# A change to a kernel

A Trainium2 kernel in raw Bass. Each change is traced through the code before it is run; then its result is given, and at the end why.

## The inputs

From the reference program:

~~~python
D_MODEL = 1024
BATCH = 1
SEQ = 512
DEPTH = 1
HEAD_DIM = 64
N_ATTN_HEADS = 8
N_KV_GROUPS = 2
HEADS_PER_GROUP = N_ATTN_HEADS // N_KV_GROUPS
ATTN_WIDTH = N_ATTN_HEADS * HEAD_DIM
CONV_WIDTH = D_MODEL - ATTN_WIDTH
KV_WIDTH = N_KV_GROUPS * HEAD_DIM
N_BRANCH = 3
CMP_BLOCK = 32
CMP_STRIDE = 16
CMP_HIDDEN = 4 * HEAD_DIM
SEL_BLOCK = 64
SEL_TOPK = 16
WINDOW = 512
Q_BLOCK = 128
CONV_K = 3
D_FF = 4 * D_MODEL
IN_WIDTH = ATTN_WIDTH + 6 * KV_WIDTH + N_BRANCH * N_ATTN_HEADS + 3 * CONV_WIDTH
EPS = 1e-6
NEG = -1e30
FORCE_BONUS = 1e4
CHUNK = 64
N_MOD = 6
M_HEADS = 4
M_QK_DIM = 128
M_V_DIM = 256
M_QK_WIDTH = M_HEADS * M_QK_DIM
M_V_WIDTH = M_HEADS * M_V_DIM
CONV_WIDTH_2 = 4
A_HEADS = 8
Q_LORA = 384
KV_LORA = 256
QK_NOPE = 128
QK_ROPE = 64
V_HEAD = 128
A_V_WIDTH = A_HEADS * V_HEAD
ROPE_THETA = 10000.0
N_BRANCHES = 2
IN_SIZES = (M_QK_WIDTH, M_QK_WIDTH, M_V_WIDTH, M_V_WIDTH, M_HEADS, M_HEADS,
            Q_LORA, KV_LORA, QK_ROPE, N_BRANCHES * D_MODEL)
def setup_inputs(seed=0):
    out = dict(first_inputs(seed))
    for name, value in second_inputs(seed + 1).items():
        if name != "x":
            out[name + "_2"] = value
    return out
def setup_inputs(seed=0):
    import zlib
    import numpy as np
    out = dict(_drawn_inputs(seed))
    spreads = {}
    factors = {'g_q': 7.37,
     'g_k': 8.0,
     'b_cmp1': 8.0,
     'b_cmp2': 7.417,
     'g_out': 3.832,
     'g_ffn_norm': 3.667,
     'mod_b_2': 4.92,
     'norm1_g_2': 8.0,
     'conv_w_2': 2.841,
     'conv_b_2': 200.0,
     'igate_b_2': 200.0,
     'fgate_b_2': 7.639,
     'q_norm_g_2': 8.0,
     'kv_norm_g_2': 8.0,
     'w_uq_2': 4.741,
     'norm2_g_2': 7.352,
     'b_group_2': 7.872,
     'b_router_2': 26.764,
     'final_norm_g_2': 21.048}
    for name, (base, spread) in spreads.items():
        noise = np.random.default_rng([zlib.crc32(name.encode()), seed]).standard_normal(out[name].shape)
        drawn = base * np.exp(spread * noise) if base else spread * noise
        out[name] = __import__('jax').numpy.asarray(drawn.astype(out[name].dtype))
    for name, factor in factors.items():
        out[name] = (out[name] * factor).astype(out[name].dtype)
    return out
~~~

## The kernel

This version passes the check below. Parts that the changes do not touch are left out, as marked.

~~~python
from contextlib import ExitStack
import concourse.bass as bass
import numpy as np
from concourse import mybir
F32 = mybir.dt.float32
F32R = mybir.dt.float32r
I32 = mybir.dt.int32
ALU = mybir.AluOpType
ACT = mybir.ActivationFunctionType
AX = mybir.AxisListType
P = 128
T = 512
D = 1024
NT = T // P
KT = D // P
# ... lines 16 to 33 left out
MV = 256
AH = 8
# ... lines 36 to 46 left out
def mixer_pieces():
    return ([("om", j) for j in range(2)] + [("qk", j) for j in range(4)] + [("om", j) for j in (2, 3)] + [("vm", j) for j in range(4)]
            + [("c3", j) for j in range(3)]
            + [(n, j) for j in range(4) for n in ("gm", "bm")]
            + [("qn", 0), ("qn", 1), ("qr",), ("va",), ("kn",)]
# ... lines 52 to 77 left out
CON = columns([("ident", P), ("tri", P), ("one", 1), ("mhalf", 1)])
# ... lines 79 to 82 left out
def plan_groups():
# ... lines 84 to 95 left out
    for n in range(12):
        g += [(w, i, "v") for w, i in CMP_STEPS.get(4 * n - CMP_LAG, ())]
        i, k = divmod(n, 6)
        g += [(("hc", "cg", "bg")[k // 2], 2 * i + k % 2, "a" if k < 2 else "v")]
    g += [("csq", 0, "v")]
# ... lines 101 to 118 left out
    g += [("h2", i, "va"[i // NT]) for i in range(2 * NT)]
# ... lines 120 to 127 left out
    g += [("vm", t, "a") for t in range(8)]
# ... lines 129 to 141 left out
    g += [("va", i, "a") for i in range(6)]
    g += [("qrT", t, "v") for t in range(NT)]
    g += [("kn", h, "a") for h in range(AH)]
    g += [("va", i, "a") for i in (6, 7)]
    g += [("yaT", i, "v") for i in range(6)]
    g += [("ga", 0, "a"), ("yaT", 6, "v"), ("yaT", 7, "v"), ("ga", 1, "a")]
# ... lines 148 to 161 left out
ATTENTION_BANKS = ("qr", "down", "om", "vm", "wout")
def bank_plan():
    where, before, last, ring = [], [], {}, 0
# ... lines 165 to 175 left out
def last_groups():
    out = {}
    for p in first_pieces() + ffn_pieces() + [("mod", m) for m in range(MOD_PIECES)] + mixer_pieces():
# ... lines 179 to 191 left out
        elif k in ("om", "vm", "wout"):
            half, part = divmod(p[1], 2)
            out[p] = GIDX[k, 4 * half + (NT - 1 if part else 0)]
        elif k == "down":
            half, part = divmod(p[2], 2)
# ... lines 197 to 203 left out
        elif k in ("qr", "kn", "va"):
# ... lines 205 to 212 left out
def build(nc, x, wp, par_d, con_d, smw_d, bias_d, par2_d, smw2_d, tab2_d, tab3_d, wexp, out):
    with ExitStack() as ctx:
        def sb(name, n, dt=F32):
            return ctx.enter_context(nc.sbuf_tensor(name, [P, n], dt))
        sems = {}
        def S(name):
            if name not in sems:
                sems[name] = ctx.enter_context(nc.semaphore(name))
            return sems[name]
# ... lines 222 to 227 left out
        with ExitStack() as early:
            third = early.enter_context(nc.sbuf_tensor("third", [P, 2 * PIECE], F32R))
            early.enter_context(nc.sbuf_tensor("below_keys", [P, 12416 - 2 * PIECE], F32))
            keys = early.enter_context(nc.sbuf_tensor("keys", [P, 4096], F32R))
        with ExitStack() as late:
            late.enter_context(nc.sbuf_tensor("below_route", [P, 13824], F32))
            route = late.enter_context(nc.sbuf_tensor("route", [P, 258], F32R))
        arena = sb("arena", 18560)
        with ExitStack() as dense:
            def part(name, n, dt=F32R):
                return dense.enter_context(nc.sbuf_tensor(name, [P, n], dt))
# ... lines 239 to 253 left out
        one = cols(con, CON, "one")
# ... lines 255 to 297 left out
        Yhv, Ylv = (t[:, :].rearrange("p (k n) -> p k n", k=KT) for t in (Yh, Yl))
# ... lines 299 to 335 left out
        nm, emn, den, rr = small(16), small(16), small(16), small(16)
# ... lines 337 to 343 left out
        rsum2, nmax2, rinv = small(16), small(2), small(16)
# ... lines 345 to 351 left out
        PT2 = AR(15360, 1024).rearrange("p (r n) -> p r n", r=2)
# ... lines 353 to 356 left out
        vm = Xv
# ... lines 358 to 369 left out
        PT3 = AR(16384, 1024).rearrange("p (r n) -> p r n", r=2)
        qrr = AR(15360, 2048).rearrange("p (t n) -> p t n", t=NT)
        ya = AR(17408, 1024)
        va = Xv
        Ch, Cl = Yhv, Ylv
# ... lines 375 to 439 left out
        OB = ctx.enter_context(nc.psum_tensor("OB", [P, 512], F32))
# ... lines 441 to 444 left out
        def wait_group(eng, what, i):
            eng.wait_ge(S("group_filled"), GIDX[what, i] + 1)
            return BANKS[WHERE[GIDX[what, i]]]
        def free_group(ins, what, i):
            ins.then_inc(S("bank_freed_" + GROUPS[GIDX[what, i]][2]), 1)
# ... lines 450 to 475 left out
        aunits = [(q, h) for q in range(NT) for h in range(AH)]
# ... lines 477 to 484 left out
        YB = [PB[1], OB]
# ... lines 486 to 493 left out
        def SPsq(f):
            return AR(10368 + 512 * f, 512) if f < 3 else SP[:, 0, :]
        block = ctx.enter_context(nc.Block())
        @block.sync
        def _(sp):
# ... lines 499 to 510 left out
            for n, p in enumerate(ORDER):
# ... lines 512 to 519 left out
                if p == ("ga", 2):
                    sp.wait_ge(S("scores_ready"), A0 + len(aunits))
                    sp.wait_ge(S("score_biased"), A0 + len(aunits))
# ... lines 523 to 537 left out
                if p == ("vm", 0):
# ... lines 539 to 545 left out
                if p == ("va",):
# ... lines 547 to 549 left out
                if p == ("wout", 0):
                    sp.wait_ge(S("values_summed"), A0 + len(aunits))
# ... lines 552 to 617 left out
        def _(pool):
            c = [0]
            def own(ins):
                c[0] += 1
                ins.then_inc(S("pool_step"), 1)
                pool.wait_ge(S("pool_step"), c[0])
            def low(p):
# ... lines 625 to 628 left out
                for q in range(4):
# ... lines 630 to 632 left out
                    ins = pool.tensor_tensor(low_[:, part], whole[:, part], high[:, part], ALU.subtract)
                    if s == 0 and q < 3:
                        ins.then_inc(S("first_low"), 1)
                ins.then_inc(S("low_split"), 1)
            def rstd_of(dst, tmp, src, n, width):
                own(pool.tensor_scalar(tmp, src, 1.0 / width, EPS, ALU.mult, ALU.add))
                return pool.tensor_tensor(dst, tmp, mhalf.to_broadcast([P, n]), ALU.pow)
            def first_parts(s):
                high, low_ = split_pair(s)
                return raw_slot(sp_list[s])[0], high.bitcast(F32), low_
            sp_list = split_pieces()
            pool.wait_ge(S("con_loaded"), 16)
            for t in range(NT):
                pool.wait_ge(S("x_squared"), t + 1)
                rstd_of(rstd[:, t:t + 1], ms[:, t:t + 1], ss[:, t:t + 1], 1, D).then_inc(S("x_rstd"), 1)
            for n, p in enumerate(sp_list[:5]):
                low(p)
                if n == 2:
                    pool.wait_ge(S("smh_done"), 1)
                    pool.tensor_tensor(sml[:, 0:SMW["_"][1]], smw, smh[:, 0:SMW["_"][1]].bitcast(F32), ALU.subtract).then_inc(S("sml_done"), 1)
            pool.wait_ge(S("ss_k"), 1)
            rstd_of(rqk[:, 0:16], msqk[:, 0:16], ssqk[:, 0:16], 16, HD).then_inc(S("heads_rstd"), 1)
            low(sp_list[6])
            for j in range(2):
                pool.wait_ge(S("ss_q"), j + 1)
                rq, mq, sq = (t[:, 16:48].rearrange("p (t c) -> p t c", t=NT)[:, :, 4 * j:4 * j + 4] for t in (rqk, msqk, ssqk))
                own(pool.tensor_scalar(mq, sq, 1.0 / HD, EPS, ALU.mult, ALU.add))
                pool.tensor_tensor(rq, mq, mhalf.unsqueeze(2).to_broadcast([P, NT, 4]), ALU.pow).then_inc(S("heads_rstd"), 1)
            for p in sp_list[8:11]:
                low(p)
            pool.wait_ge(S("ss_kc"), 1)
            own(pool.tensor_scalar(msk[0:32, :], ssk[0:32, :], 1.0 / HD, EPS, ALU.mult, ALU.add))
# ... lines 665 to 670 stand in the diff
            pool.wait_ge(S("ss_attn"), 1)
            rstd_of(rqk[:, 0:4], msqk[:, 0:4], ssqk[:, 0:4], NT, 512).then_inc(S("heads_rstd"), 1)
            for p in sp_list[17:20]:
                low(p)
            for p in sp_list[20:23]:
                low(p)
            pool.wait_ge(S("ss_x"), 1)
            pool.wait_ge(S("ss_last"), 1)
            rstd_of(rstd, ms, ss, NT, D).then_inc(S("rstd_x"), 1)
            NB1 = len(first_pieces()) + len(ffn_pieces())
            for p in sp_list[23:NB1]:
                low(p)
            om_whole, om_high, om_low = first_parts(NB1)
            for t in range(NT):
                if t == 0:
                    pool.wait_ge(S("high_split"), NB1 + 1)
                    wait_raw(pool, sp_list[NB1])
                for q in ((0, 1), (2,), (3,), ())[t]:
                    part = slice(q * (PIECE // 4), (q + 1) * (PIECE // 4))
                    ins = pool.tensor_tensor(om_low[:, part], om_whole[:, part], om_high[:, part], ALU.subtract)
                    if q == 3:
                        ins.then_inc(S("low_split"), 1)
                if t < NT - 1:
                    pool.wait_ge(S("ss_x"), t + 2)
                else:
                    pool.wait_ge(S("ss_last"), 2)
                rstd_of(rstd2[:, t:t + 1], ms2[:, t:t + 1], ss2[:, t:t + 1], 1, D).then_inc(S("rstd_x"), 1)
            pool.wait_ge(S("smh_done"), 2)
            pool.tensor_tensor(sml[:, 0:SMW2["gr"][0]], smw2[:, 0:SMW2["gr"][0]], smh[:, 0:SMW2["gr"][0]].bitcast(F32), ALU.subtract).then_inc(S("sml_done"), 1)
            NC3 = NB1 + 15
            for p in sp_list[NB1 + 1:NC3]:
# ... lines 702 to 721 left out
            pool.sem_inc(S("over_stored"), 1)
# ... lines 723 to 733 left out
            with pool.Fori(0, OVER // WS) as i:
                for v in range(WS):
                    with pool.If(WS * i + v < blocks):
# ... lines 737 to 741 left out
                        pool.sem_inc(S("gather_turn"), 1)
                        gather(v, idxc[0:BS, v:v + 1])
                        pool.wait_ge(S("y_copied"), b + 1)
                        pool.sem_inc(S("gather_turn"), 1)
                        scatter(v % 2, idxp[:, v:v + 1])
                        pool.wait_ge(S(f"y_stored{v % 2}"), 16 * (NE // 2) + 32 * i + 16 * (v // 2) + 16)
                        pool.sem_inc(S("over_stored"), 1)
# ... lines 749 to 755 left out
        def _(act):
            c = [0]
            def own(ins):
                c[0] += 1
                ins.then_inc(S("act_step"), 1)
                act.wait_ge(S("act_step"), c[0])
# ... lines 762 to 778 left out
            def tile_high(i):
                t, half = divmod(i, 2)
# ... lines 781 to 845 left out
            for t in range(len(units) + 3):
# ... lines 847 to 870 left out
                if t in (52, 54, 56, 58):
                    f = (t - 52) // 2
                    wait_freed(act, "bg", 3)
                    if f < 3:
                        act.activation(SPsq(f), conv[:, f, :], ACT.Square).then_inc(S("conv_sq"), 1)
                    act.activation(Yhv[:, 4 + f, :], conv[:, f, :], ACT.Copy, scale=cols(par, PAR, "g_out")[:, 4 + f:5 + f]).then_inc(S("conv_high"), 1)
            act.wait_ge(S("probs_transposed"), len(units) - 1)
            act.activation(SPsq(3), conv[:, 3, :], ACT.Square).then_inc(S("conv_sq"), 1)
            high(16)
            act.wait_ge(S("attn_sum"), NT * 2)
            transposed_high("aT", 4, Yhv, cols(par, PAR, "g_out"))
# ... lines 882 to 890 left out
            for r in range(FQ):
                for j in range(4):
                    high(s)
                    s += 1
                    for f in range(2):
# ... lines 896 to 903 left out
                        act.activation(Yhv[:, 2 * j + f, :], frelu[:, i % 2, :], ACT.Square).then_inc(S("ffn_high"), 1)
# ... lines 905 to 969 left out
            for j in range(4):
# ... lines 971 to 973 left out
                for t in range(NT if j % 2 else 0):
                    b = wait_group(act, "vm", 4 * half + t)
                    free_group(act.activation(vm[:, t, half * 512:(half + 1) * 512], b[:, :], ACT.Copy), "vm", 4 * half + t)
# ... lines 977 to 982 left out
            def mixed_high(f):
                b = wait_group(act, "yT", f)
                act.activation(Yhv[:, f, :], b[:, :], ACT.Copy, scale=0.5).then_inc(S("yT_high"), 1)
            for t in range(len(munits) + 3):
# ... lines 987 to 994 left out
                if t % 3 == 2 and t < 18:
                    i = t // 3
                    j, tp = divmod(i, 2)
# ... lines 998 to 1032 left out
            def value_rows(i):
                b = wait_group(act, "va", i)
                free_group(act.activation(va[:, i // 2, (i % 2) * 512:(i % 2 + 1) * 512], b[:, :], ACT.Copy), "va", i)
# ... lines 1036 to 1044 left out
            def aunit(u):
                q, h = aunits[u]
# ... lines 1047 to 1050 left out
            def attended_high(q):
                for i in range(2):
                    b = wait_group(act, "yaT", 2 * q + i)
                    act.activation(Yhv[:, 4 * i:4 * i + 4, q * P:(q + 1) * P], b[:, :].rearrange("p (f n) -> p f n", f=4), ACT.Copy).then_inc(S("yaT_high"), 1)
            for t in range(len(aunits) + 4):
# ... lines 1056 to 1058 left out
                if t < len(aunits):
                    aunit(t)
                if t >= 11 and (t - 11) % 8 == 0 and t < len(aunits):
# ... lines 1062 to 1088 left out
            def turned(n):
                t, half = divmod(n, 2)
# ... lines 1091 to 1140 left out
        def _(dve):
            c = [0]
            def own(ins):
                c[0] += 1
                ins.then_inc(S("dve_step"), 1)
                dve.wait_ge(S("dve_step"), c[0])
# ... lines 1147 to 1150 left out
            def transposed_low(what, n, dst, high, scale):
                for f in range(n):
                    b = wait_group(dve, what, f)
                    dve.wait_ge(S(what + "_high"), f + 1)
                    free_group(dve.scalar_tensor_tensor(dst[:, f, :], b[:, :], scale[:, f:f + 1], high[:, f, :].bitcast(F32),
                                                        ALU.mult, ALU.subtract), what, f)
            def low(s):
# ... lines 1158 to 1161 left out
                for q in range(4):
# ... lines 1163 to 1165 left out
                    ins = dve.tensor_tensor(low_[:, part], whole[:, part], high[:, part], ALU.subtract)
# ... lines 1167 to 1176 left out
            def tile_low(t):
                for i in (2 * t, 2 * t + 1):
                    dve.wait_ge(S("h0_high"), i + 1)
                    fs, ts = slice(4 * (i % 2), 4 * (i % 2) + 4), slice(t * P, (t + 1) * P)
                    dve.tensor_tensor(Hlv[:, fs, ts], h_scaled[:, i], Hhv[:, fs, ts].bitcast(F32), ALU.subtract).then_inc(S("h0_low"), 1)
# ... lines 1182 to 1216 left out
            for cc in range(2):
                ins = dve.tensor_tensor(Yl[:, 0:1984].rearrange("p (c k g i) -> p c k g i", c=2, k=16, g=2)[:, cc],
                                        AR(14464, 1984).rearrange("p (c g k i) -> p c k g i", c=2, g=2, k=16)[:, cc],
                                        Yh[:, 2048:4032].bitcast(F32).rearrange("p (c k g i) -> p c k g i", c=2, k=16, g=2)[:, cc], ALU.subtract)
# ... lines 1221 to 1238 left out
            def keys_low(c4):
                b = wait_group(dve, "kT", c4)
                dve.wait_ge(S("heads_high"), c4 + 1)
                free_group(dve.scalar_tensor_tensor(kTl[:, c4, :], b[:, :], gk[:, 1 + c4 // 2:2 + c4 // 2], kTh[:, c4, :].bitcast(F32),
                                                    ALU.mult, ALU.subtract), "kT", c4)
            def queries_low(h):
# ... lines 1245 to 1247 left out
                free_group(dve.scalar_tensor_tensor(q, b[64:P, :], gq[64:P, :], q.bitcast(F32), ALU.mult, ALU.subtract), "qT", h)
# ... lines 1249 to 1289 left out
            def cmp_step(t):
# ... lines 1291 to 1318 left out
                if t == 5:
                    b = wait_group(dve, "cmpkT", 0)
                    dve.wait_ge(S("heads_high"), 4 + NH + 1)
                    free_group(dve.scalar_tensor_tensor(kcTl, b[:, 0:64].rearrange("p (g i) -> p g i", g=2), gk[:, 0:1], kcTh.bitcast(F32),
                                                        ALU.mult, ALU.subtract), "cmpkT", 0)
                if t == 8:
# ... lines 1325 to 1330 left out
                    dve.tensor_tensor(svr, svr, cmaxn.unsqueeze(2).to_broadcast([P, 32, 32]), ALU.subtract).then_inc(S("cmp_shifted"), 1)
# ... lines 1332 to 1368 left out
                dve.tensor_copy(PTs[:, u % 2, 0:nk], PB[u % 2][:, 0:nk]).then_inc(S("pt_copied"), 1)
            def weighted(v):
                ty, q = divmod(v, NT)
# ... lines 1372 to 1376 left out
                ins = dve.tensor_tensor(otmp.rearrange("p (h d) -> p h d", h=8), OB[:, :].rearrange("p (h d) -> p h d", h=8),
# ... lines 1378 to 1387 left out
            def conv_group(g):
                i, k = divmod(g, 6)
# ... lines 1390 to 1406 left out
            def conv_low(f):
                dve.wait_ge(S("conv_high"), f + 1)
                dve.scalar_tensor_tensor(Ylv[:, 4 + f, :], conv[:, f, :], go[:, 4 + f:5 + f], Yhv[:, 4 + f, :].bitcast(F32),
                                         ALU.mult, ALU.subtract).then_inc(S("conv_low"), 1)
            for t in range(len(units) + 3):
# ... lines 1412 to 1425 left out
                if t == len(units) + 1:
                    b = wait_group(dve, "csq", 0)
                    free_group(dve.tensor_copy(ssqk[:, 4:8], b[:, 0:4]), "csq", 0)
# ... lines 1429 to 1438 left out
            transposed_low("aT", 4, Ylv, Yhv, go)
# ... lines 1440 to 1465 left out
            for r in range(FQ):
                for j in range(4):
                    if m < MOD_PIECES:
                        mod_part(m)
                    for f in range(2):
# ... lines 1471 to 1474 left out
                        dve.tensor_tensor(Ylv[:, 2 * j + f, :], fsq[:, i % 2, :], Yhv[:, 2 * j + f, :].bitcast(F32), ALU.subtract).then_inc(S("ffn_sq"), 1)
# ... lines 1476 to 1512 left out
            def half_low(half, t):
                dve.wait_ge(S("h2_high"), NT * half + t + 1)
                fs, ts = slice(4 * half, 4 * half + 4), slice(t * P, (t + 1) * P)
                dve.tensor_tensor(Hlv[:, fs, ts], htmp[:, t % 2, :].rearrange("p (f n) -> p f n", f=4), Hhv[:, fs, ts].bitcast(F32),
                                  ALU.subtract).then_inc(S("h2_low"), 1)
# ... lines 1518 to 1563 left out
            dve.tensor_tensor(lf, lf, flog, ALU.subtract).then_inc(S("lf_ready"), 1)
# ... lines 1565 to 1571 left out
            dve.tensor_tensor(cc_, ifr[:, :, 0:4], Bc, ALU.subtract).then_inc(S("c_ready"), 1)
# ... lines 1573 to 1576 left out
            dve.wait_ge(S("tables_loaded"), TABLES["causal"])
            dve.wait_ge(S("ogate_done"), 2)
            dve.wait_ge(S("qk_done"), 8)
            def mdecay(u):
                h, q = munits[u]
                nk = (q + 1) * P
                own(dve.tensor_tensor_reduce(Eb[:, u % 2, 0:nk], crow[:, h, 0:nk], causal[:, T - nk:T], -1.0, 3e38,
                                             ALU.add, ALU.min, nm[:, u:u + 1]))
                dve.tensor_scalar(nm[:, u:u + 1], nm[:, u:u + 1], 0.0, None, ALU.min).then_inc(S("decay_biased"), 1)
            def mscore(u):
                h, q = munits[u]
                nk = (q + 1) * P
                dve.wait_ge(S("scores_ready"), M0 + u + 1)
                dve.wait_ge(S("decay_ready"), u + 1)
                if u >= 2:
                    dve.wait_ge(S("probs_transposed"), M0 + u - 1)
                dve.tensor_tensor_reduce(SP2[:, u % 2, 0:nk], SA[u % 2][:, 0:nk], Eb[:, u % 2, 0:nk], MSCALE, 0.0,
                                         ALU.mult, ALU.add, den[:, u:u + 1]).then_inc(S("score_biased"), 1)
                dve.wait_ge(S("score_biased"), M0 + u + 1)
                own(dve.scalar_tensor_tensor(rr[:, u:u + 1], den[:, u:u + 1], -1.0, den[:, u:u + 1], ALU.mult, ALU.max))
                dve.wait_ge(S("floor_ready"), u + 1)
                own(dve.tensor_tensor(rr[:, u:u + 1], rr[:, u:u + 1], emn[:, u:u + 1], ALU.max))
                own(dve.reciprocal(rr[:, u:u + 1], rr[:, u:u + 1]))
            def mcopied(u):
                h, q = munits[u]
                nk = (q + 1) * P
                dve.wait_ge(S("probs_transposed"), M0 + u + 1)
                if u >= 2:
                    dve.wait_ge(S("values_summed"), M0 + u - 1)
                dve.tensor_copy(PT2[:, u % 2, 0:nk], PB[u % 2][:, 0:nk]).then_inc(S("pt_copied"), 1)
            def mout(u):
# ... lines 1608 to 1614 stand in the diff
                free_group(dve.scalar_tensor_tensor(Ylv[:, f, :], b[:, :], 0.5, Yhv[:, f, :].bitcast(F32), ALU.mult, ALU.subtract), "yT", f)
            mdecay(0)
            for t in range(len(munits) + 3):
                if 0 <= t - 3 < len(munits):
                    mout(t - 3)
                if t + 1 < len(munits):
                    mdecay(t + 1)
                if t < len(munits):
                    mscore(t)
                if 0 <= t - 1 < len(munits):
                    mcopied(t - 1)
                if t in MIXED_AT:
                    for f in MIXED_AT[t]:
                        mixed_low(f)
            mixed_low(6)
            mixed_low(7)
            for i in range(8):
                b = wait_group(dve, "bm", i)
                wait_freed(dve, "gm", i)
                free_group(dve.scalar_tensor_tensor(merged[:, i, :], tg[:, i % 2, :], 1.0, b[:, :], ALU.add, ALU.mult), "bm", i)
                if i == 3:
                    dve.wait_ge(S("heads_rstd"), 7)
                    for t in range(NT):
                        dve.tensor_scalar(c3[:, t, 0:CQ], c3[:, t, 0:CQ], rsc[:, t:t + 1], None, ALU.mult)
                        ins = dve.tensor_scalar(c3[:, t, CQ:CQ + CKV], c3[:, t, CQ:CQ + CKV], rsc[:, 4 + t:5 + t], None, ALU.mult)
                    ins.then_inc(S("kr_normed"), 1)
            for f in range(5):
                b = wait_group(dve, "cT2", f)
                dve.wait_ge(S("cT2_high"), f + 1)
                sc = cols(par, PAR2, "g_cq")[:, f:f + 1] if f < 3 else cols(par, PAR2, "g_ckv")[:, f - 3:f - 2]
                free_group(dve.scalar_tensor_tensor(Cl[:, f, :], b[:, :], sc, Ch[:, f, :].bitcast(F32), ALU.mult, ALU.subtract), "cT2", f)
            dve.wait_ge(S("tables_loaded"), TABLES["cos"])
            def rope(dst1, dst2, x1, x2, cs, sn, t1, t2):
                own(dve.tensor_tensor(t1, x1, cs, ALU.mult))
                own(dve.tensor_tensor(t2, x2, sn, ALU.mult))
                own(dve.tensor_tensor(dst1, t1, t2, ALU.subtract))
# ... lines 1651 to 1659 left out
            rt = ya.rearrange("p (r h n) -> p r h n", r=4, h=8)
            for t in range(NT):
                b = wait_group(dve, "qr", t)
                bx = b[:, :].rearrange("p (h n) -> p h n", h=8)
                dst = qrr[:, t, :].rearrange("p (h n) -> p h n", h=8)
                cs = cosT[:, t:t + 1, :].to_broadcast([P, 8, 32])
                sn = sinT[:, t:t + 1, :].to_broadcast([P, 8, 32])
                if t:
                    wait_freed(dve, "qr", t - 1)
                ins = rope(dst[:, :, 0:32], dst[:, :, 32:64], bx[:, :, 0:32], bx[:, :, 32:64], cs, sn, rt[:, 0], rt[:, 1])
                free_group(ins, "qr", t)
            for t in range(NT):
                b = wait_group(dve, "qrT", t)
                free_group(dve.tensor_copy(qrT[:, :, t * P:(t + 1) * P], b[:, :].rearrange("p (c n) -> p c n", c=4)), "qrT", t)
            dve.wait_ge(S("tables_loaded"), TABLES["chunk"])
            def abiased(u):
                q, h = aunits[u]
                nk = (q + 1) * P
                dve.wait_ge(S("scores_ready"), A0 + u + 1)
                if u >= 2:
                    dve.wait_ge(S("probs_transposed"), A0 + u - 1)
                dve.tensor_tensor_reduce(SP3[:, u % 2, 0:nk], SA[u % 2][:, 0:nk], chunk[:, T - nk:T], -ASCALE, 3e38,
                                         ALU.add, ALU.min, nmax2[:, u % 2:u % 2 + 1]).then_inc(S("score_biased"), 1)
            def acopied(u):
                q, h = aunits[u]
                nk = (q + 1) * P
                dve.wait_ge(S("probs_transposed"), A0 + u + 1)
                if u >= 2:
                    dve.wait_ge(S("values_summed"), A0 + u - 1)
                dve.tensor_copy(PT3[:, u % 2, 0:nk], PB[u % 2][:, 0:nk]).then_inc(S("pt_copied"), 1)
            def aout(u):
                q, h = aunits[u]
                j = (q % 2) * 8 + h
                dve.wait_ge(S("values_summed"), A0 + u + 1)
# ... lines 1694 to 1700 stand in the diff
                if t < len(aunits):
                    abiased(t)
                if 0 <= t - 1 < len(aunits):
                    acopied(t - 1)
                if t >= 11 and (t - 11) % 8 == 0:
                    q = (t - 11) // 8
                    for i in range(2):
                        b = wait_group(dve, "yaT", 2 * q + i)
                        dve.wait_ge(S("yaT_high"), 2 * q + i + 1)
                        free_group(dve.tensor_tensor(Ylv[:, 4 * i:4 * i + 4, q * P:(q + 1) * P], b[:, :].rearrange("p (f n) -> p f n", f=4),
                                                     Yhv[:, 4 * i:4 * i + 4, q * P:(q + 1) * P].bitcast(F32), ALU.subtract), "yaT", 2 * q + i)
            def merged_low(f):
                dve.wait_ge(S("merged_high"), f + 1)
                dve.tensor_tensor(Hlv[:, f, :], merged[:, f, :], Hhv[:, f, :].bitcast(F32), ALU.subtract).then_inc(S("merged_low"), 1)
            for i in range(8):
                if i == 6:
                    wait_group(dve, "ga", 7)
                    for f in range(6):
                        merged_low(f)
                b = wait_group(dve, "ba", i)
                wait_freed(dve, "ga", i)
                free_group(dve.scalar_tensor_tensor(tba[:, i % 2, :], tga[:, i % 2, :], 1.0, b[:, :], ALU.add, ALU.mult), "ba", i)
                wait_freed(dve, "ba", i)
                dve.tensor_tensor(merged[:, i, :], merged[:, i, :], tba[:, i % 2, :], ALU.add).then_inc(S("merged_done"), 1)
            for f in (6, 7):
                merged_low(f)
            def routing_tables():
                dve.wait_ge(S("tables_loaded"), TABLES["tab3"])
                dve.tensor_copy(tri_r, cols(con, CON, "tri"))
                dve.tensor_copy(one_r, one.to_broadcast([P, 2]))
                dve.tensor_scalar(second[:, 0:4], cols(tab3, TAB3, "tok")[:, 0:4], -8.0 * T, None, ALU.add)
                dve.tensor_scalar(second[:, 4:8], cols(tab3, TAB3, "tok")[:, 4:8], -7.0 * T, None, ALU.add)
                dve.memset(half_of[0:BS, :], 16.0 * T)
                dve.memset(half_of[BS:P, :], 16.0 * T + 1)
                dve.memset(slot_i.bitcast(F32), float(T))
                dve.tensor_tensor(triex[0:32, :], cols(con, CON, "tri")[0:32, 0:32], ident[0:32, 0:32], ALU.subtract)
            wait_freed(dve, "g1r", 1)
            dve.wait_ge(S("x_back"), 16)
            for half in range(2):
                for t in range(NT):
                    i = 4 * half + t
                    b = wait_group(dve, "wout", i)
                    w = wtmp[:, i % 2, :]
                    own(dve.tensor_tensor(w, b[:, :], g1row[:, half * 512:(half + 1) * 512], ALU.mult))
                    xt = Xv[:, t, half * 512:(half + 1) * 512]
# ... lines 1746 to 1763 left out
            for h, bank in enumerate((SA[0], b)):
                tt = slice(2 - 2 * h, 4 - 2 * h)
                ins = dve.tensor_tensor(Lg[:, tt, :], bank[:, 36 * tt.start:36 * tt.stop].rearrange("p (t n) -> p t n", t=2),
                                        rstd2[:, tt].unsqueeze(2).to_broadcast([P, 2, 36]), ALU.mult)
# ... lines 1768 to 1771 left out
            dve.tensor_tensor(gsh, Lg[:, :, 0:4], bc(gmx, 4), ALU.subtract).then_inc(S("group_shifted"), 1)
# ... lines 1773 to 1778 left out
            own(dve.tensor_tensor(insh, insh, bc(m1, EG), ALU.subtract))
# ... lines 1780 to 1783 left out
            own(dve.tensor_tensor(d2, d2, bc(m2, EG), ALU.subtract))
# ... lines 1785 to 1794 left out
            free_group(dve.tensor_tensor(Sl, b[:, 0:128].rearrange("p (t n) -> p t n", t=NT), Aa.bitcast(F32), ALU.subtract), "rank", 0)
# ... lines 1796 to 1799 left out
            own(dve.tensor_tensor(own64, cols(tab3, TAB3, "iota_b")[:, 0:NE], ps64, ALU.subtract))
# ... lines 1801 to 1810 left out
            own(dve.tensor_tensor(dst_b, slots, dst_r, ALU.subtract))
# ... lines 1812 to 1832 left out
            own(dve.tensor_scalar(bexpf, OB[:, 0:OVER], float(NE - 1), None, ALU.min))
# ... lines 1834 to 1906 left out
        def _(pe):
# ... lines 1908 to 2096 left out
            def values(u):
# ... lines 2098 to 2101 left out
                    pe.wait_ge(S("out_freed"), v)
                for k in range(q + 1):
                    ins = pe.matmul(OB[:, h * HD:(h + 1) * HD], PTs[:, u % 2, k * P:(k + 1) * P],
                                    Zv[:, k, ty, (h // 4) * HD:(h // 4 + 1) * HD], start=k == 0, stop=k == q)
                ins.then_inc(S("values_summed"), 1)
            bank = None
            def conv_quarter(t):
                nonlocal bank
                g, part = divmod(t, 4)
                i, k6 = divmod(g, 6)
                name = ("hc", "cg", "bg")[k6 // 2]
                f = k6 % 2
                a, b = (w.rearrange("p (k n) -> p k n", n=PC) for w in weights((name, i)))
                if part == 0:
                    bank = group(name, 2 * i + f)
                for k in range(2 * part, 2 * part + 2):
                    ins = split3(bank[:, :], (a[:, k, f * P:(f + 1) * P], b[:, k, f * P:(f + 1) * P]), (Hhv[:, k, :], Hlv[:, k, :]),
                                 k == 0, k == KT - 1)
                if part == 3:
                    filled(ins)
            for t in range(len(units) + 3):
                if t < len(units):
                    scores(t)
                if t == 0:
                    narrow_turned("gl", gl_rows, 24)
                cmp_step(t - CMP_LAG)
                if t < 48:
                    conv_quarter(t)
                if 0 <= t - 1 < len(units):
                    turned(t - 1)
                if 0 <= t - 2 < len(units):
# ... lines 2133 to 2142 stand in the diff
                    pe.wait_ge(S("attn_sum"), 2 * NT)
                    for f in range(4):
                        transposes("aT", f, [Oat[:, tt, f * P:(f + 1) * P] for tt in range(NT)])
            pe.wait_ge(S("conv_low"), 4)
            wide_rows("wo", ("wo", 1), 4, 1, act=(Yhv, Ylv), whole=True, before=attention_turned)
            wait_freed(pe, "aT", 3)
            for n in (0, 2, 3):
                wide_rows("wo", ("wo", n), 4 * n, n % 2, act=(Yhv, Ylv), whole=True)
            wait_freed(pe, "wo", 15)
            for f in range(KT):
                transposes("h1", f, [Xv[:, t, f * P:(f + 1) * P] for t in range(NT)])
            def mod_piece(m):
                bank = group("mod", m)
                pe.wait_ge(S("mod_summed"), m + 1)
                for f in range(2):
                    ins = pe.matmul(bank[:, f:f + 1], macc[:, m % 2, f * P:(f + 1) * P], one, start=True, stop=True)
                filled(ins)
            m = 0
            for r in range(FQ):
                for j in range(4):
                    a, b = (w.rearrange("p (k n) -> p k n", n=PC) for w in weights(("up", r, j)))
                    for f in range(2):
                        bank = group("up", (r * 4 + j) * 2 + f)
                        for k in range(KT):
                            if r == j == f == 0:
                                wait_freed(pe, "h1", k)
                            ins = split3(bank[:, :], (a[:, k, f * P:(f + 1) * P], b[:, k, f * P:(f + 1) * P]), (Hhv[:, k, :], Hlv[:, k, :]),
                                         k == 0, k == KT - 1)
                        filled(ins)
                    if m < MOD_PIECES:
                        mod_piece(m)
                        m += 1
                for j in range(4):
                    wide_rows("down", ("down", r, j), (r * 2 + j // 2) * 4, j % 2, act=(Yhv, Ylv), ready=8 * r if j < 2 else None)
# ... lines 2177 to 2182 left out
            def between(t):
                for n in ((), (3,), (4, 5), (6, 7))[t]:
                    tile_turned(*divmod(n, NT))
# ... lines 2186 to 2223 left out
            pe.wait_ge(S("lf_ready"), 1)
            tri = cols(con, CON, "tri")
            bank = group("cum", 0)
            for t in range(NT):
                for k in range(t + 1):
                    ins = pe.matmul(bank[:, 4 * t:4 * t + 4], tri if k == t else one.to_broadcast([P, P]), lf[:, k, :], start=k == 0, stop=k == t)
            filled(ins)
            pe.wait_ge(S("c_ready"), 1)
            for h in range(MH):
                bank = group("crow", h)
                for t in range(NT):
                    ins = pe.matmul(bank[:, t * P:(t + 1) * P], cc_[:, t, h:h + 1].to_broadcast([P, P]), ident, start=True, stop=True)
                filled(ins)
            for j in range(4):
                wide_rows("vm", ("vm", j), 4 * (j // 2), j % 2)
            wait_freed(pe, "vm", 7)
            pe.wait_ge(S("qk_done"), 8)
            def mscores(u):
                h, q = munits[u]
                nk = (q + 1) * P
                pe.wait_ge(S("score_biased"), M0 + u - 1)
                pe.matmul(SA[u % 2][:, 0:nk], qkT[:, h, q * P:(q + 1) * P], qkT[:, MH + h, 0:nk], start=True, stop=True).then_inc(S("scores_ready"), 1)
            def mturned(u):
                h, q = munits[u]
                pe.wait_ge(S("score_biased"), M0 + u + 1)
                pe.wait_ge(S("pt_copied"), M0 + u - 1)
                for k in range(q + 1):
                    ins = pe.transpose(PB[u % 2][:, k * P:(k + 1) * P], SP2[:, u % 2, k * P:(k + 1) * P], ident)
                ins.then_inc(S("probs_transposed"), 1)
            def mvalues(u):
                h, q = munits[u]
# ... lines 2255 to 2264 stand in the diff
                nonlocal bank
                i, part = divmod(t, 3)
                j, tp = divmod(i, 2)
                a, b = (w.rearrange("p (k n) -> p k n", n=PC) for w in weights(("c3", j)))
                if part == 0:
                    bank = group("c3", i)
                steps = [(jj, k) for jj in range(2) for k in range(KT)]
                for jj, k in steps[(0, 6, 11)[part]:(6, 11, 16)[part]]:
                    tt = 2 * tp + jj
                    ins = split3(bank[:, jj * PC:(jj + 1) * PC], (Hhv[:, k, tt * P:(tt + 1) * P], Hlv[:, k, tt * P:(tt + 1) * P]),
                                 (a[:, k, :], b[:, k, :]), k == 0, k == KT - 1)
                if part == 2:
                    filled(ins)
            def mixed_turned(h):
                pe.wait_ge(S("m_out"), 4 * h + 4)
                for f in range(2 * h, 2 * h + 2):
                    transposes("yT", f, [To[:, t, f * P:(f + 1) * P] for t in range(NT)])
            for t in range(len(munits) + 2):
                if t < len(munits):
                    mscores(t)
                if t < 16:
                    c3_third(t)
                if t == 17:
                    c3_third(17)
                    mixed_turned(2)
                if 0 <= t - 1 < len(munits):
                    mturned(t - 1)
                if t == 16:
                    c3_third(16)
                if 0 <= t - 2 < len(munits):
# ... lines 2295 to 2300 left out
            for j in range(4):
                if j:
                    features("gm", ("gm", j), 2 * j)
                features("bm", ("bm", j), 2 * j, act=(Yhv, Ylv), source=None if j else "yT")
# ... lines 2305 to 2317 left out
            def value_rows(i, w):
                t, half = divmod(i, 2)
                cols_ = slice(half * 512, (half + 1) * 512)
                bank = group("va", i)
# ... lines 2322 to 2325 left out
            wr = [w[:, 0:1536].rearrange("p (k n) -> p k n", n=512) for w in weights(("qr",))]
            for t in range(NT):
                rope_rows(t, wr)
            wv = [w.rearrange("p (k n) -> p k n", n=1024) for w in weights(("va",))]
            for i in range(6):
                value_rows(i, wv)
            for t in range(NT):
                wait_freed(pe, "qr", t)
                transposes("qrT", t, [qrr[:, t, c * P:(c + 1) * P] for c in range(4)])
            features("kn", ("kn",), 0, ng=8, act=(Ch, Cl), kts=range(3, 5), ncols=1024)
            for i in (6, 7):
                value_rows(i, wv)
            wait_freed(pe, "kn", 7)
            wait_freed(pe, "qrT", 3)
            wait_freed(pe, "krT", 0)
            def ascores(u):
                q, h = aunits[u]
                nk = (q + 1) * P
                r = slice(64 * (h % 2), 64 * (h % 2) + 64)
                pe.wait_ge(S("score_biased"), A0 + u - 1)
                pe.matmul(SA[u % 2][:, 0:nk], qn[:, h, q * P:(q + 1) * P], kn[:, h, 0:nk], start=True, stop=False)
                pe.matmul(SA[u % 2][:, 0:nk], qrT[r, h // 2, q * P:(q + 1) * P], krT[r, 0:nk], start=False, stop=True).then_inc(S("scores_ready"), 1)
            def aturned(u):
                q, h = aunits[u]
                pe.wait_ge(S("probs_ready"), M0 + u + 1)
                pe.wait_ge(S("pt_copied"), A0 + u - 1)
                for k in range(q + 1):
                    ins = pe.transpose(PB[u % 2][:, k * P:(k + 1) * P], SP3[:, u % 2, k * P:(k + 1) * P], ident)
                ins.then_inc(S("probs_transposed"), 1)
            def avalues(u):
                q, h = aunits[u]
# ... lines 2357 to 2366 stand in the diff
                pe.wait_ge(S("a_out"), 8 * q + 8)
                for i in range(2):
                    transposes("yaT", 2 * q + i, [ya[:, (4 * i + f) * P:(4 * i + f + 1) * P] for f in range(4)])
            for t in range(len(aunits) + 2):
                if t < len(aunits):
                    ascores(t)
                if 0 <= t - 1 < len(aunits):
                    aturned(t - 1)
                if t >= 11 and (t - 11) % 8 == 0:
                    attended_turned((t - 11) // 8)
                if t == len(aunits) + 1:
                    one_feature("ga", ("ga", 0), 0, 0, range(4))
                if 0 <= t - 2 < len(aunits):
                    avalues(t - 2)
            one_feature("ga", ("ga", 0), 0, 0, range(4, KT))
            attended_turned(3)
            one_feature("ga", ("ga", 0), 1, 1)
            wait_freed(pe, "yaT", 7)
            for j in range(4):
                if j:
                    features("ga", ("ga", j), 2 * j)
                features("ba", ("ba", j), 2 * j, act=(Yhv, Ylv))
            for i in range(2):
                bank = group("g1r", i)
                for k in range(4):
                    ins = pe.matmul(bank[:, k * P:(k + 1) * P], modv[:, 2, 4 * i + k:4 * i + k + 1].to_broadcast([P, P]), ident, start=True, stop=True)
                filled(ins)
            for i in range(2):
                bank = group("g2r", i)
                for k in range(4):
                    ins = pe.matmul(bank[:, k * P:(k + 1) * P], modv[:, 5, 4 * i + k:4 * i + k + 1].to_broadcast([P, P]), ident, start=True, stop=True)
                filled(ins)
            for j in range(4):
                pe.wait_ge(S("merged_low"), KT if j % 2 else KT // 2)
                wide_rows("wout", ("wout", j), 4 * (j // 2), j % 2)
            def token_turned(t):
                for half in range(2):
                    transposes("xT", 2 * t + half, [Xv[:, t, (4 * half + f) * P:(4 * half + f + 1) * P] for f in range(4)])
            for t in range(NT):
                wait_freed(pe, "wout", 4 + t)
                token_turned(t)
            for n in (5, 6, 7):
                wait_freed(pe, "xT", n)
            bank = group("gr", 0)
# ... lines 2411 to 2439 left out
            ins = pe.matmul(bank[:, 33:34], one[0:32, :].to_broadcast([32, P]), nbc[0:32, :], start=True, stop=True)
# ... lines 2441 to 2449 left out
            pe.matmul(OB[:, 0:OVER], one[0:32, :].to_broadcast([32, P]), cmpe[0:32, :], start=True, stop=True).then_inc(S("ended_summed"), 1)
# ... lines 2451 to 2552 left out
def _piece(inp, p):
# ... lines 2554 to 2559 left out
    if k in ("wo", "down", "om", "vm", "wout"):
        m = {"wo": inp["w_o"][0], "down": inp["w_down"][0][p[1] * D:(p[1] + 1) * D], "om": w2[:, 2048:3072], "vm": w2[:, 1024:2048],
             "wout": inp["w_out_2"][0]}[k]
        half, part = divmod(p[-1], 2)
# ... lines 2564 to 2652 left out
~~~

## The check

Each version is built for the chip and then run in the instruction-level simulator with its race detector on. The run must end, and the outputs must be finite and agree with the reference within bounds. A version can fail by a data race, a semaphore race, a deadlock, NaN or inf, wrong values, a read of memory that it has not written, or a refusal by the build. The simulator fills memory that was never written with NaN and refuses most reads of bytes that still belong to an earlier tile.

## Change 1, to the kernel above

~~~diff
--- before.py
+++ after.py
@@ -665,6 +665,10 @@
             pool.tensor_tensor(rsk[0:32, :], msk[0:32, :], mhalf[0:32, :].to_broadcast([32, 2]), ALU.pow).then_inc(S("heads_rstd"), 1)
             for p in sp_list[11:16]:
                 low(p)
+            for f in range(1, 4):
+                pool.wait_ge(S("conv_sq"), f + 1)
+                own(pool.tensor_tensor(SPsq(0), SPsq(0), SPsq(f), ALU.add))
+            pool.sem_inc(S("conv_summed"), 1)
             wait_freed(pool, "csq", 0)
             rstd_of(rqk[:, 4:8], msqk[:, 4:8], ssqk[:, 4:8], NT, 512).then_inc(S("heads_rstd"), 1)
             low(sp_list[16])
@@ -1608,7 +1612,7 @@
                 h, q = munits[u]
                 dve.wait_ge(S("values_summed"), M0 + u + 1)
                 yt = To[:, q, h * MV:(h + 1) * MV]
-                dve.scalar_tensor_tensor(yt, OB[:, 0:MV], rr[:, u:u + 1], yt, ALU.mult, ALU.mult).then_inc(S("m_out"), 1)
+                dve.scalar_tensor_tensor(yt, OB[:, (u % 2) * MV:(u % 2 + 1) * MV], rr[:, u:u + 1], yt, ALU.mult, ALU.mult).then_inc(S("m_out"), 1)
             def mixed_low(f):
                 b = wait_group(dve, "yT", f)
                 dve.wait_ge(S("yT_high"), f + 1)
@@ -1694,7 +1698,7 @@
                 own(dve.reciprocal(rinv[:, j:j + 1], rsum2[:, j:j + 1]))
                 if h == 0 and q:
                     wait_group(dve, "yaT", 2 * q - 1)
-                dve.tensor_scalar(ya[:, h * P:(h + 1) * P], OB[:, 0:P], rinv[:, j:j + 1], None, ALU.mult).then_inc(S("a_out"), 1)
+                dve.tensor_scalar(ya[:, h * P:(h + 1) * P], OB[:, (u % 2) * P:(u % 2 + 1) * P], rinv[:, j:j + 1], None, ALU.mult).then_inc(S("a_out"), 1)
             for t in range(len(aunits) + 4):
                 if 0 <= t - 3 < len(aunits):
                     aout(t - 3)
@@ -2133,10 +2137,9 @@
                     values(t - 2)
                 if t == len(units):
                     csq = group("csq", 0)
-                    pe.wait_ge(S("conv_sq"), 4)
+                    pe.wait_ge(S("conv_summed"), 1)
                     for tt in range(NT):
-                        for f in range(4):
-                            ins = pe.matmul(csq[:, tt:tt + 1], SPsq(f)[:, tt * P:(tt + 1) * P], one, start=f == 0, stop=f == 3)
+                        ins = pe.matmul(csq[:, tt:tt + 1], SPsq(0)[:, tt * P:(tt + 1) * P], one, start=True, stop=True)
                     filled(ins)
             def attention_turned(t):
                 if t == 2:
@@ -2255,10 +2258,10 @@
                 pe.wait_ge(S("pt_copied"), M0 + u + 1)
                 if u == 0:
                     pe.wait_ge(S("out_freed"), 8)
-                if u:
-                    pe.wait_ge(S("m_out"), u)
+                if u >= 2:
+                    pe.wait_ge(S("m_out"), u - 1)
                 for k in range(q + 1):
-                    ins = pe.matmul(OB[:, 0:MV], PT2[:, u % 2, k * P:(k + 1) * P], vm[:, k, h * MV:(h + 1) * MV],
+                    ins = pe.matmul(OB[:, (u % 2) * MV:(u % 2 + 1) * MV], PT2[:, u % 2, k * P:(k + 1) * P], vm[:, k, h * MV:(h + 1) * MV],
                                     start=k == 0, stop=k == q)
                 ins.then_inc(S("values_summed"), 1)
             def c3_third(t):
@@ -2357,10 +2360,10 @@
                 pe.wait_ge(S("pt_copied"), A0 + u + 1)
                 if u == 0:
                     wait_freed(pe, "va", 7)
-                if u:
-                    pe.wait_ge(S("a_out"), u)
+                if u >= 2:
+                    pe.wait_ge(S("a_out"), u - 1)
                 for k in range(q + 1):
-                    ins = pe.matmul(OB[:, 0:P], PT3[:, u % 2, k * P:(k + 1) * P], va[:, k, h * P:(h + 1) * P],
+                    ins = pe.matmul(OB[:, (u % 2) * P:(u % 2 + 1) * P], PT3[:, u % 2, k * P:(k + 1) * P], va[:, k, h * P:(h + 1) * P],
                                     start=k == 0, stop=k == q)
                 ins.then_inc(S("values_summed"), 1)
             def attended_turned(q):
~~~

### Trace

1. The diff, hunk by hunk.
 - Pool: after `low(sp_list[11:16])`, three adds fold `SPsq(1..3)` into `SPsq(0)`, waiting on `conv_sq` and then raising the new `conv_summed`.
 - DVE `mout`: reads `OB[:, (u % 2) * MV:...]`, halves 0:256 and 256:512.
 - DVE `aout`: reads `OB[:, (u % 2) * P:...]`, columns 0:128 and 128:256.
 - PE csq: waits `conv_summed >= 1`, then four one-matmul groups from `SPsq(0)`.
 - PE `mvalues`: the `m_out` wait becomes `u - 1` for `u >= 2`, with output in the alternating half.
 - PE `avalues`: the same with `a_out`, in 128-column parts.

2. Pool fold, values. ACT raises `conv_sq` for f = 0, 1, 2 at t = 52, 54, 56 and for f = 3 after the loop, all on one engine. Pool at f = 1 waits 2, so `SPsq(0)` and `SPsq(1)` are written; f = 2 waits 3; f = 3 waits 4, which covers `SP[:, 0, :]`. Each add is wrapped in `own`, whose line `pool.wait_ge(S("pool_step"), c[0])` waits for completion before the next add reads `SPsq(0)`. `pool.sem_inc(S("conv_summed"), 1)` comes after the third such wait, so it cannot run ahead of the data. Both inputs and the output are SBUF, legal for Pool. The total is the same sum of squares regrouped in fp32.

3. Does the fold race with PE or later writers? PE reads only `SPsq(0)` after `conv_summed`. A later overwriter of `SPsq(1..3)` ordered behind the csq fill is ordered behind Pool's reads too, since PE's fill follows `conv_summed`. Other overwriters in the left-out lines cannot be checked there.

4. Could the fold deadlock? PE at `t == len(units)` now depends on Pool having finished `low(sp_list[11:16])`. The conv weights are consumed at `if t < 48: conv_quarter(t)`, before this point. The Pool sequence groups 16, 17:20, then 20:23 before `ss_x`; that fits wo at 15 to 18 with three pair slots, so pieces up to 14 belong to work before csq. The piece lists are left out, so this is an inference from the printed order. Pool already had to wait for `wait_freed(pool, "csq", 0)` at this place, so `conv_sq` adds no later dependency to Pool itself. No printed cycle arises.

5. csq groups. `start=True, stop=True` on four columns of one bank: each start clears the bank's bits but not data, and no group accumulates later. DVE reads `b[:, 0:4]`, all written.

6. Extents of `OB`. It is `[P, 512]` F32, 2048 bytes per partition, one PSUM bank. `MV = 256`, so u = 0 uses bytes 0 to 1023 and u = 1 bytes 1024 to 2047. In attention u = 0 uses bytes 0 to 511 and u = 1 bytes 512 to 1023. All are within bounds. Readers and writers use the same parity, so each `mout(u)` reads what `mvalues(u)` wrote.

7. Does a start in one half destroy the other? `mvalues(u)` begins after `mvalues(u - 1)` in PE order; the Trainium skill's PSUM page says `first_mm` clears bits and not data. Group u - 1 is already closed, so its finished sum stays. Values are safe on that account.

8. Is the write of one half ordered against the DVE read of the other? The old wait `m_out >= u` put `mout(u - 1)` before `mvalues(u)`. The new wait `m_out >= u - 1` puts only `mout(u - 2)` before it. The other wait is `pt_copied >= M0 + u + 1`, raised by `mcopied(u)`. DVE trip t runs `mout(t - 3)`, `mdecay(t + 1)`, `mscore(t)`, `mcopied(t - 1)`.
 - u = 1: `mcopied(1)` is in DVE trip 2; `mout(0)` is in trip 3, after it. `mvalues(1)` has no `m_out` wait at all.
 - u = 8: `mcopied(8)` is in trip 9, `mout(7)` in trip 10; `m_out >= 7` is met by `mout(6)` in trip 9.
 - u = 15: `mcopied(15)` is in trip 16, `mout(14)` in trip 17.
 So `pt_copied` never implies `mout(u - 1)`.

9. Does any other PE wait close it? PE trip t = u + 2 runs `mscores(u + 2)`, waiting `score_biased >= M0 + u + 1`, satisfied by `mscore(u)`. `mturned(u + 1)` waits `score_biased >= M0 + u + 2`, raised by `mscore(u + 1)` in DVE trip u + 1, before `mout(u - 1)`, and `pt_copied >= M0 + u`, older still. `mixed_turned` waits on `m_out` only at sparse trips. In the other direction, `mout(u - 1)` waits `values_summed >= M0 + u`, which is `mvalues(u - 1)`, not `mvalues(u)`. Nothing orders the pair either way.

10. Do they meet in time? After `mcopied(8)`, DVE's next instruction is `mout(7)` unless `MIXED_AT` holds trip 9, and its `values_summed` can already be met; the same `pt_copied` releases PE's `mvalues(8)`. Both then access `OB` on all 128 partitions: PE writes columns 0:256 while DVE reads 256:512. The skill's PSUM page says a TensorE write and a VectorE read in the same bank and quadrant collide even at disjoint columns, and the hardware does not arbitrate. Splitting columns inside one bank therefore does not separate them.

11. Attention repeats it. `acopied(u)` is in DVE trip u + 1 and `aout(u - 1)` in trip u + 2, and `avalues(u)` waits only `a_out >= u - 1`. For u = 1, PE writes 128:256 while DVE reads 0:128 of the same bank. `ya` is still written and read under unchanged waits.

12. Weighing. The csq fold holds on the printed lines, and the bounds and values of the halves are right. The removed dependency leaves PE writes and DVE reads of bank `OB` unordered, in the mixer from u = 1, and the schedule brings them together. The forecast is a race reported as a PSUM bank conflict, met first in `mvalues` against `mout`.

Verdict before the run: it fails with a data race (chance of passing: 8 in 100).

### Result

The version failed with a data race.

~~~text
PsumBankConflict: PSUM bank conflict (core 0): PE WRITE(OB) and the earlier DVE READ(OB) both use PSUM bank 7, partitions 0-31, and nothing orders them: the earlier instruction is DVE instruction #825 and engine PE is only synchronized with DVE instructions through #824.
Prior Instruction I-4898 : DVE TensorScalarPtr wait:S[values_summed]>=65 out=[dt.float32@arena_set+4096:[[18560, 128], [1, 256]]] in=[dt.float32@OB_set:[[512, 128], [1, 256]], dt.float32@st_set+260:[[384, 128], [1, 1]], dt.float32@arena_set+4096:[[18560, 128], [1, 256]]] op0=AluOpType.mult reverse0=False op1=AluOpType.mult reverse1=False apply_transpose=False is_tensor_scalar_addr=False is_scalar_tensor_tensor=True is_tensor_tensor_scan=False negate_second_output=False  update:S[m_out]++1
Current Instruction I-11277 :  PE Matmult wait:S[pt_copied]>=66 out=[dt.float32@OB_set+256:[[512, 128], [1, 256]]] in=[dt.float32@X_set:[[4096, 128], [1, 256]], dt.float32@arena_set+15872:[[18560, 128], [1, 128]]] start_tensor_calc=True stop_tensor_calc=False tile_size=(128, 128) tile_position=(0, 0) 
~~~

## Why change 1 failed

Another version passed the same check. Against the failing version (the hunks that bear on the fault; one other is left out):

~~~diff
--- before.py
+++ after.py
@@ -1612,7 +1612,7 @@
                 h, q = munits[u]
                 dve.wait_ge(S("values_summed"), M0 + u + 1)
                 yt = To[:, q, h * MV:(h + 1) * MV]
-                dve.scalar_tensor_tensor(yt, OB[:, (u % 2) * MV:(u % 2 + 1) * MV], rr[:, u:u + 1], yt, ALU.mult, ALU.mult).then_inc(S("m_out"), 1)
+                dve.scalar_tensor_tensor(yt, OB[:, 0:MV], rr[:, u:u + 1], yt, ALU.mult, ALU.mult).then_inc(S("m_out"), 1)
             def mixed_low(f):
                 b = wait_group(dve, "yT", f)
                 dve.wait_ge(S("yT_high"), f + 1)
@@ -1698,21 +1698,20 @@
                 own(dve.reciprocal(rinv[:, j:j + 1], rsum2[:, j:j + 1]))
                 if h == 0 and q:
                     wait_group(dve, "yaT", 2 * q - 1)
-                dve.tensor_scalar(ya[:, h * P:(h + 1) * P], OB[:, (u % 2) * P:(u % 2 + 1) * P], rinv[:, j:j + 1], None, ALU.mult).then_inc(S("a_out"), 1)
-            for t in range(len(aunits) + 4):
+                dve.tensor_scalar(ya[:, h * P:(h + 1) * P], OB[:, 0:P], rinv[:, j:j + 1], None, ALU.mult).then_inc(S("a_out"), 1)
+            for t in range(len(aunits) + 5):
                 if 0 <= t - 3 < len(aunits):
                     aout(t - 3)
                 if t < len(aunits):
                     abiased(t)
                 if 0 <= t - 1 < len(aunits):
                     acopied(t - 1)
-                if t >= 11 and (t - 11) % 8 == 0:
-                    q = (t - 11) // 8
-                    for i in range(2):
-                        b = wait_group(dve, "yaT", 2 * q + i)
-                        dve.wait_ge(S("yaT_high"), 2 * q + i + 1)
-                        free_group(dve.tensor_tensor(Ylv[:, 4 * i:4 * i + 4, q * P:(q + 1) * P], b[:, :].rearrange("p (f n) -> p f n", f=4),
-                                                     Yhv[:, 4 * i:4 * i + 4, q * P:(q + 1) * P].bitcast(F32), ALU.subtract), "yaT", 2 * q + i)
+                if t >= 11 and (t - 11) % 8 < 2:
+                    q, i = divmod(t - 11, 8)
+                    b = wait_group(dve, "yaT", 2 * q + i)
+                    dve.wait_ge(S("yaT_high"), 2 * q + i + 1)
+                    free_group(dve.tensor_tensor(Ylv[:, 4 * i:4 * i + 4, q * P:(q + 1) * P], b[:, :].rearrange("p (f n) -> p f n", f=4),
+                                                 Yhv[:, 4 * i:4 * i + 4, q * P:(q + 1) * P].bitcast(F32), ALU.subtract), "yaT", 2 * q + i)
             def merged_low(f):
                 dve.wait_ge(S("merged_high"), f + 1)
                 dve.tensor_tensor(Hlv[:, f, :], merged[:, f, :], Hhv[:, f, :].bitcast(F32), ALU.subtract).then_inc(S("merged_low"), 1)
@@ -2258,10 +2257,10 @@
                 pe.wait_ge(S("pt_copied"), M0 + u + 1)
                 if u == 0:
                     pe.wait_ge(S("out_freed"), 8)
-                if u >= 2:
-                    pe.wait_ge(S("m_out"), u - 1)
+                if u:
+                    pe.wait_ge(S("m_out"), u)
                 for k in range(q + 1):
-                    ins = pe.matmul(OB[:, (u % 2) * MV:(u % 2 + 1) * MV], PT2[:, u % 2, k * P:(k + 1) * P], vm[:, k, h * MV:(h + 1) * MV],
+                    ins = pe.matmul(OB[:, 0:MV], PT2[:, u % 2, k * P:(k + 1) * P], vm[:, k, h * MV:(h + 1) * MV],
                                     start=k == 0, stop=k == q)
                 ins.then_inc(S("values_summed"), 1)
             def c3_third(t):
@@ -2360,10 +2359,10 @@
                 pe.wait_ge(S("pt_copied"), A0 + u + 1)
                 if u == 0:
                     wait_freed(pe, "va", 7)
-                if u >= 2:
-                    pe.wait_ge(S("a_out"), u - 1)
+                if u:
+                    pe.wait_ge(S("a_out"), u)
                 for k in range(q + 1):
-                    ins = pe.matmul(OB[:, (u % 2) * P:(u % 2 + 1) * P], PT3[:, u % 2, k * P:(k + 1) * P], va[:, k, h * P:(h + 1) * P],
+                    ins = pe.matmul(OB[:, 0:P], PT3[:, u % 2, k * P:(k + 1) * P], va[:, k, h * P:(h + 1) * P],
                                     start=k == 0, stop=k == q)
                 ins.then_inc(S("values_summed"), 1)
             def attended_turned(q):
~~~

The message pairs `mout(0)` with `mvalues(1)`. The DVE wait `values_summed` >= 65 is `M0 + u + 1` for u = 0, so M0 = 64; the PE wait `pt_copied` >= 66 is then u = 1, writing at OB+256, the second half.

OB is `[P, 512]` F32, 2048 bytes per partition, one PSUM bank. Alternating 256-column halves therefore stay in one bank. The change also loosened the wait to `if u >= 2: pe.wait_ge(S("m_out"), u - 1)`, so `mvalues(1)` has no `m_out` wait. Its remaining wait is met by `mcopied(1)` in DVE trip 2, while `mout(0)` comes in trip 3. That fits the message: PE is synchronized through #824 (likely `mcopied(1)`), and the read is #825.

The deciding rule is in the message and on the skill's PSUM page: two engines on one bank and quadrant must be ordered, even at disjoint columns. The repair's `if u: pe.wait_ge(S("m_out"), u)` makes `mvalues(u)` wait for `mout(u - 1)`, a real cure; the return to `OB[:, 0:MV]` then makes that wait necessary for the data as well. The `a_out` wait and `OB[:, 0:P]` do the same in attention, where the failure was not run.

A chip would be harmed if the two overlap: the PSUM page measures a TensorE write against a VectorE read raising `PSUM_COLLISION`, colliding readers mostly getting wrong data.

The trace in hindsight. The forecast was right. Step 8 decided it, by placing `mcopied(1)` in DVE trip 2 and `mout(0)` in trip 3; step 10 added the bank rule. 

Step 10's "DVE's next instruction is `mout(7)`" rests on `MIXED_AT`, which is left out, and step 9's "Nothing orders the pair either way" does not examine `c3_third` or the left-out `mixed_turned` calls; the message confirms u = 1 only. Steps 3 and 4 lean on left-out lines, and "three pair slots" is a guess. The passing version keeps the Pool fold and `conv_summed`, which settles those doubts for the check. Step 11's second fault is absent from the passing version, which waits `a_out` >= u.

To carry over. When a PSUM accumulator is split into alternating column halves and the producer's wait is relaxed by one unit, check whether both halves lie in one 2 KiB bank: a TensorE write and a VectorE read there still need ordering, disjoint columns or not.
